# A change to a kernel

A Trainium2 kernel in raw Bass. Each change is traced through the code before it is run; then its result is given, and at the end why.

## The inputs

From the reference program:

~~~python
D_MODEL = 1024
BATCH = 1
SEQ = 128
DEPTH = 1
DEC_BATCH = 1
DEC_SEQ = 1024
PAST_LEN = 128
GRID_W = 64
CHUNK = 128
A_GROUPS = 4
A_GROUP_DIM = 128
A_WIDTH = A_GROUPS * A_GROUP_DIM
MLA_HEADS = 4
QK_NOPE = 128
QK_ROPE = 64
ROPE_DIM = QK_ROPE
V_DIM = 128
Q_RANK = 384
KV_RANK = 256
B_WIDTH = MLA_HEADS * V_DIM
Q_BLOCK = 128
ROPE_THETA = 10000.0
IN_COLS = 2 * A_WIDTH + Q_RANK + KV_RANK + ROPE_DIM
SPLITS = (A_WIDTH, 2 * A_WIDTH, 2 * A_WIDTH + Q_RANK, 2 * A_WIDTH + Q_RANK + KV_RANK)
MIX_WIDTH = A_WIDTH + B_WIDTH
N_KEYS = 128
N_EXPERTS = N_KEYS * N_KEYS
PEER_HEADS = 8
PEER_HALF = 128
PEER_QDIM = 2 * PEER_HALF
PEER_TOPK = 16
PEER_BLOCK = 128
ALPHA = (2.0 * DEPTH) ** 0.25
BETA = (8.0 * DEPTH) ** -0.25
EPS = 1e-6
kernel_name = "hybrid_diffusion_chunkmlp_mla_peer_step"
_drawn_inputs = setup_inputs
def setup_inputs(seed: int = 0) -> dict:
    key = jax.random.key(seed)
    ks = jax.random.split(key, 32)
    f32 = jnp.float32
    nrm = lambda k, shape, s: jax.random.normal(k, shape, f32) * s
    L, D = DEPTH, D_MODEL
    return {
        "x_prompt": nrm(ks[0], (BATCH, SEQ, D), 1.0),
        "x_sample": nrm(ks[1], (DEC_BATCH, DEC_SEQ, D), 1.0),
        "cache_ckv": nrm(ks[2], (DEC_BATCH, L, PAST_LEN, KV_RANK), 1.0),
        "cache_krope": nrm(ks[3], (DEC_BATCH, L, PAST_LEN, ROPE_DIM), 1.0),
        "c": nrm(ks[4], (DEC_BATCH, D), 1.0),
        "c_ctx": nrm(ks[5], (D,), 1.0),
        "w_mod": nrm(ks[6], (L, D, 6 * D), D ** -0.5),
        "b_mod": nrm(ks[7], (L, 6 * D), 0.01),
        "w_in": nrm(ks[8], (L, D, IN_COLS), D ** -0.5),
        "w_s": nrm(ks[9], (L, A_GROUPS, CHUNK, CHUNK), CHUNK ** -0.5),
        "b_s": 1.0 + nrm(ks[10], (L, A_GROUPS, CHUNK), 0.01),
        "g_q": 1.0 + nrm(ks[11], (L, Q_RANK), 0.01),
        "w_qb": nrm(ks[12], (L, Q_RANK, MLA_HEADS * (QK_NOPE + QK_ROPE)), Q_RANK ** -0.5),
        "g_kv": 1.0 + nrm(ks[13], (L, KV_RANK), 0.01),
        "w_kvb": nrm(ks[14], (L, KV_RANK, MLA_HEADS * (QK_NOPE + V_DIM)), KV_RANK ** -0.5),
        "w_o": nrm(ks[15], (L, MIX_WIDTH, D), BETA * MIX_WIDTH ** -0.5),
        "ln1_g": 1.0 + nrm(ks[16], (L, D), 0.01),
        "ln1_b": nrm(ks[17], (L, D), 0.01),
        "w_pq": nrm(ks[18], (L, D, PEER_HEADS * PEER_QDIM), D ** -0.5),
        "sub_keys": nrm(ks[19], (L, PEER_HEADS, 2, N_KEYS, PEER_HALF), PEER_HALF ** -0.5),
        "u_tab": nrm(ks[20], (L, N_EXPERTS, D), D ** -0.5),
        "v_tab": nrm(ks[21], (L, N_EXPERTS, D), BETA),
        "ln2_g": 1.0 + nrm(ks[22], (L, D), 0.01),
        "ln2_b": nrm(ks[23], (L, D), 0.01),
    }
def setup_inputs(seed=0):
    import zlib
    import numpy as np
    out = dict(_drawn_inputs(seed))
    spreads = {}
    factors = {'cache_ckv': 4.936,
     'cache_krope': 6.761,
     'b_s': 6.266,
     'g_q': 8.0,
     'g_kv': 5.393,
     'ln2_g': 5.634,
     'ln2_b': 5.816}
    for name, (base, spread) in spreads.items():
        noise = np.random.default_rng([zlib.crc32(name.encode()), seed]).standard_normal(out[name].shape)
        drawn = base * np.exp(spread * noise) if base else spread * noise
        out[name] = __import__('jax').numpy.asarray(drawn.astype(out[name].dtype))
    for name, factor in factors.items():
        out[name] = (out[name] * factor).astype(out[name].dtype)
    return out
~~~

## The kernel

This version passes the check below. Parts that the changes do not touch are left out, as marked.

~~~python
import itertools
import math
from contextlib import ExitStack
import numpy as np
import concourse.bass as bass
from concourse import mybir
F32 = mybir.dt.float32
F32R = mybir.dt.float32r
BF16 = mybir.dt.bfloat16
U32 = mybir.dt.uint32
ALU = mybir.AluOpType
ACT = mybir.ActivationFunctionType
AX = mybir.AxisListType
P = 128
D = 1024
DK = D // P
SEQ, DEC, PAST = 128, 1024, 128
T = SEQ + DEC
NT = T // P
G, GD = 4, 128
AW = G * GD
H, NOPE, ROPE, VD = 4, 128, 64, 128
# ... lines 23 to 26 left out
KT = NT + 1
NKS = (KT - 1) * P
CW = 384
SCALE = 1.0 / math.sqrt(NOPE + ROPE)
PH, NKEY, TOPK = 8, 128, 16
HS = 2 * PH
PAIRS = PH * TOPK
NE = NKEY * NKEY
# ... lines 35 to 42 left out
U = 8
SW = D + 2 * P
STILES = (6, 7, 8)
DENSE = ((3, 4, 5), (0, 1, 2))
LAST = NT - 1
NS = len(STILES)
ND = len(DENSE)
GRID = NE * CW
ZW = 1536
# ... lines 52 to 67 left out
        self.eng, self.sem, self.n = eng, sem, 0
# ... lines 69 to 76 left out
        self.eng, self.sem, self.n = eng, sem, 0
# ... lines 78 to 81 left out
def build(nc, a):
    es = ExitStack()
    used = set()
    def sb(stack, name, shape, dt=F32):
        return stack.enter_context(nc.sbuf_tensor(name, shape, dt))
    def sem(name):
        assert name not in used
        used.add(name)
        return es.enter_context(nc.semaphore(name))
# ... lines 91 to 97 stand in the diff
        modc = sb(es, "modc", [P, 6 * DK, 2])
        sp1 = sb(es, "sp1", [P, 2, DK, 2])
        silu = sb(es, "silu", [P, DK, 2])
        slots = sb(es, "slots", [P, NT, SW])
        carry = sb(es, "carry", [P, 2 * D])
        work = sb(es, "work", [P, 2 * DK * 512])
        first_in = [sem(f"f_{n}") for n in ("u0", "u1", "v0", "v1")]
        with ExitStack() as mid:
            big = sb(mid, "big", [P, KT * H * P * 2])
# ... lines 107 to 109 left out
            mixer_inputs(nc, a, sb, sem, PS, ident, modc, sp1, silu, slots, carry, work, big, krT, kT, vv, g_dram)
            placed = [sem(f"g_placed{d}") for d in range(len(DMA_TILES))]
            lists_of = middle(nc, a, sb, sem, PS, ident, modc, sp1, silu, slots, carry, work, first_in, big, krT, kT, vv, x1_dram, gate_dram, g_dram, placed)
        experts(nc, a, sb, sem, PS, slots, carry, work, first_in, lists_of, x1_dram, g_dram, gate_dram, placed)
def cells_of(g_dram, i):
    return g_dram[1][:, :] if i in DENSE[1] else g_dram[0][:, :, :, :].rearrange("c p k (t o) -> (c p k t) o", o=1)
def place(pool, slots, g_dram, placed, d, h, first=0, last=TOPK):
# ... lines 117 to 125 left out
def mixer_inputs(nc, a, sb, sem, PS, ident, modc, sp1, silu, slots, carry, work, big, krT, kT, vv, g_dram):
    with ExitStack() as c:
# ... lines 128 to 157 left out
        sd = sb(c, "sd", [P, G + 2])
        rs = sb(c, "rs", [P, G + 2])
        NJ, NM = 2 * DK, 4
        free = work[:, 4352:7424]
        sel = sb(c, "sel_a", [3, 2])
        flat = slots[:, :, :].rearrange("p n c -> p (n c)")
        wm = [tile[:, k * DK * 512:(k + 1) * DK * 512] for tile in (big, flat) for k in range(2)]
# ... lines 165 to 176 stand in the diff
        xl, x1l, rl = sem("a_x"), sem("a_xone"), sem("a_rot")
        h_ready, z_ready = sem("a_h"), sem("a_z")
        gelu_u, gelu_v, sq_q, sq_kv, sd_ready = (sem(f"a_{n}") for n in ("gu", "gv", "sqq", "sqkv", "sd"))
        chain, var_ready, v_std, lat_ready, gate_ready, mixed = (sem(f"a_{n}") for n in (
            "chain", "var", "vstd", "lat", "gate", "mixed"))
# ... lines 182 to 186 left out
        with nc.Block() as block:
            @block.sync
            def _(sp):
                sp.dma_start(cond[:, :, :], a["cond"]).then_inc(cl, 16)
                sp.dma_start(mrow[2:3, :, :], a["b_mod"]).then_inc(cl, 16)
                for ch in range(NM):
                    sp.dma_start(wm[ch], a["w_mod"][ch, :, :]).then_inc(ml[ch], 16)
                sp.dma_start(xt[:, :, :], a["xT"][0, :, :, :]).then_inc(xl, 16)
# ... lines 195 to 200 stand in the diff
                for dst, src in ((b_s, "b_s"), (g_q, "g_q"), (g_kv, "g_kv")):
                    sp.dma_start(dst[:, :], a[src]).then_inc(wl, 16)
                for dst, src in ((w_s, "w_s"), (w_qn, "w_qn"), (w_qr, "w_qr")):
                    sp.dma_start(dst[:, :, :], a[src]).then_inc(wl, 16)
# ... lines 205 to 214 left out
            def _(pool):
                pool.memset(ident[:, :], 0.0).then_inc(id0, 1)
                pool.wait_ge(id0, 1)
# ... lines 218 to 223 stand in the diff
                pool.memset(krT[0:ROPE, 1, :], 0.0).then_inc(zero_set, 1)
# ... lines 225 to 227 left out
                for b in range(NZ):
                    if b >= 4:
                        pool.wait_ge(zeroed[b % 4], b // 4 * 16)
                    at = b * P * ZW
                    pool.dma_start(g_dram[1][at:at + P * ZW, :].rearrange("(p c) o -> p (c o)", p=P),
                                   zero).then_inc(zeroed[b % 4], 16)
                for b in range(P // TB):
                    for part in range(4):
                        pool.wait_ge(zeroed[part], (NZ // 4 + b) * 16)
                        ks = slice(part * NKEY // 4, (part + 1) * NKEY // 4)
                        pool.dma_start(g_dram[0][ZB + b, :, ks, :].rearrange("p k t -> p (k t)"),
# ... lines 239 to 244 stand in the diff
                        o = out[:, part * ROPE:(part + 1) * ROPE].rearrange("p (a b f) -> p a b f", a=2, b=2)
# ... lines 246 to 249 left out
            def dve_tile(dve, i, m):
                ch = Count(dve, chain)
# ... lines 252 to 339 left out
            def act_tile(act, i, slot, first=False, last=False, end=False):
# ... lines 341 to 350 left out
                key = 0 if first else i * P + P
# ... lines 352 to 361 left out
                act.activation(vv[:, row, :], PS[6][:, :], ACT.Copy).then_inc(v_ev, 1)
                act.wait_ge(tra, i + 1)
                act.activation(flat[:, bass.ds(i * SW, 4 * P)].rearrange("p (g t) -> p g t", g=G), PS[5][:, :].rearrange("p (g t) -> p g t", g=G),
                               ACT.Copy).then_inc(ao_ev, 1)
                act.wait_ge(trq, i + 1)
                act.activation(flat[:, bass.ds(i * SW + D, 2 * P)].rearrange("p (h t) -> p h t", h=2), PS[7][:, 0:2 * P].rearrange("p (h t) -> p h t", h=2),
                               ACT.Copy).then_inc(qr_ev, 1)
            @block.scalar
            def _(act):
# ... lines 371 to 375 left out
                mod_h(act, 1, 1, 1, src=hT1)
                act.wait_ge(k_mm, 1)
                act.activation(kT[:, :, P:2 * P], PS[7][:, :].rearrange("p (h t) -> p h t", h=H),
# ... lines 379 to 384 stand in the diff
                act.dma_start(a["new_ckv"], ckv[:, :]).then_inc(stored, 16)
# ... lines 386 to 459 left out
            def _(pe):
# ... lines 461 to 463 left out
                def columns(ch):
                    pe.wait_ge(m_row, ch + 1)
                    for k in range(4):
                        at = 8 * ch + 2 * k
# ... lines 468 to 470 left out
                for ch in range(NM):
                    pe.wait_ge(ml[ch], 16)
# ... lines 473 to 475 left out
                    mm.then_inc(m_used, 1)
                    if ch:
                        columns(ch - 1)
                columns(NM - 1)
                pe.wait_ge(kl, 48)
# ... lines 481 to 486 stand in the diff
                finish(pe, 0)
# ... lines 488 to 495 left out
def middle(nc, a, sb, sem, PS, ident, modc, sp1, silu, slots, carry, work, first_in, big, krT, kT, vv, x1_dram, gate_dram, g_dram, placed):
    NH = NT * H
    NSLOT = NH + 8
    CAND = PAIRS + 8
# ... lines 500 to 506 stand in the diff
        if n <= H:
            if n < H:
                number("mod", 2 * n)
            if n:
                number("use", 2 * n - 1)
                if not 2 <= 2 * n - 1 < 6:
                    number("use2", 2 * n - 1)
            if n < H:
                number("mod", 2 * n + 1)
# ... lines 516 to 547 stand in the diff
        return n + b if n < H else H + 3 * (n - H) + b
    def width(n, b):
# ... lines 550 to 556 stand in the diff
        bo = sb(c, "bo", [P, H, P])
# ... lines 558 to 570 left out
        mv = sb(c, "mv1", [P, 2])
# ... lines 572 to 578 stand in the diff
        itb = sb(c, "itb", [P, HS, TOPK], BF16)
# ... lines 580 to 584 left out
        key = sb(c, "key", [P, HS, TOPK, TOPK], BF16)
        eq = sb(c, "eq", [P, HS, TOPK, TOPK], BF16)
# ... lines 587 to 599 left out
        flat = big[:, :]
# ... lines 601 to 609 left out
        NU, BU, UD = P // U, TB // U, 3
# ... lines 611 to 619 left out
        wr_in = [sem(f"b_wr{k}") for k in range(2)]
        free = [sem(f"b_free{k}") for k in range(2)]
        w_mm, const_in, x1_out, gate_out = (sem(f"b_{n}") for n in ("wmm", "const", "x1out", "gateout"))
        row_in, x_in = ([sem(f"b_{n}{k}") for k in range(2)] for n in ("rowin", "xin"))
        s_ready, m_part, m_max, b_ready, e_ev, r_sum, r_ready, t_ready, t_ev, av_ready, n_ready, bo_ev = (
            sem(f"b_{n}") for n in ("s", "mp", "mm", "b", "e", "rsum", "r", "t", "tev", "av", "n", "bo"))
        k_ready, sel_ready, sp_ready = (sem(f"b_{n}") for n in ("k16", "sel", "sp"))
        xa, ve_ready, sd_ready, x1_ready, chain = (sem(f"b_{n}") for n in ("xa", "ve", "sd", "x1", "chain"))
# ... lines 628 to 630 left out
        def emptied(*key):
            w = W[key]
            return free[w % 2], w // 2 + 1
        with nc.Block() as block:
            @block.sync
            def _(sp):
                def load(*key):
# ... lines 638 to 645 stand in the diff
                        sp.wait_ge(w_mm, W["turn", i - 2, 1] + 1)
                    sp.dma_start(xt[:, i % 2, :], a["x"][i * P:(i + 1) * P, :]).then_inc(x_in[i % 2], 16)
                for n in range(NSLOT):
                    i, h = divmod(n, H)
                    if n < H:
                        for k in range(2):
                            load("mod", 2 * n + k)
                            if 2 * n + k >= 2:
                                sp.wait_ge(w_mm, W[("use2" if ("use2", 2 * n + k - 2) in W else "use"), 2 * n + k - 2] + 1)
                            sp.dma_start(mrow[2:3, k, :], a["b_row"][2 * n + k:2 * n + k + 1, :]).then_inc(row_in[k], 16)
# ... lines 656 to 674 stand in the diff
                            load_x(i + 1)
                    if n == H:
                        for ch in (6, 7):
                            sp.wait_ge(*emptied("use", ch))
# ... lines 679 to 685 stand in the diff
                    sp.dma_start(work[:, (2 + k) * D:(3 + k) * D], a["v"][k, :, :]).then_inc(first_in[2 + k], 16)
                for b in range(len(ONE_HOT) * P // TB):
                    sp.wait_ge(st_ev, 2 * BU * (b + 1))
                    sp.dma_start(g_dram[0][AT + b, :, :, :], stage[:, b % 2, :, :]).then_inc(st_out[b % 2], 16)
# ... lines 690 to 709 left out
            def _(pe):
                def bank(*key):
                    w = W[key]
                    if w >= 2:
                        pe.wait_ge(free[w % 2], w // 2)
                    return PS[6 + w % 2]
                def weights(*key):
                    at = WEIGHTS.index(key)
                    pe.wait_ge(wr_in[at % 2], (at // 2 + 1) * 16)
                    return wr[:, at % 2, :]
                def mod(ch):
# ... lines 721 to 743 left out
                def mix(i, half):
                    if half == 0:
                        pe.wait_ge(bo_ev, H * (i + 1))
                    w, ps = weights("mix", i, half), bank("mix", i, half)
                    for k in range(DK):
                        left = slots[:, i, k * P:(k + 1) * P] if k < G else bo[:, k - G, :]
                        mm = pe.matmul(ps[:, :], left, w[:, k * 512:(k + 1) * 512], start=(k == 0), stop=(k == DK - 1))
                    mm.then_inc(w_mm, 1)
                def turn(i, half):
                    ps = bank("turn", i, half)
                    pe.wait_ge(x1_ready, i + 1)
                    for k in range(4):
                        at = (4 * half + k) * P
                        mm = pe.transpose(ps[:, k * P:(k + 1) * P], xt[:, i % 2, at:at + P], ident[:, :])
                    mm.then_inc(w_mm, 1)
                def back(i, half):
                    ps = bank("back", i, half)
                    for k in range(4):
# ... lines 762 to 786 stand in the diff
                    key0 = P if i else 0
                    for b in range(groups(n)):
# ... lines 789 to 792 left out
                        pe.matmul(PS[b][:, 0:w], slots[:, i, (G + h) * P:(G + h + 1) * P], kT[:, h, ks],
                                  start=True, stop=False)
                        at = DK * P + (h // 2) * P
                        pe.matmul(PS[b][:, 0:w], slots[:, i, at:at + P], krT[:, h % 2, ks],
                                  start=False, stop=True).then_inc(s_ready, 1)
                def turned(n, first, last):
                    for b in range(first, min(last, groups(n) if n < NH else 1)):
# ... lines 800 to 802 left out
                        if n and b == 0:
                            pe.wait_ge(n_ready, n)
# ... lines 805 to 823 left out
                def turn_ids(d):
                    for w in range(2):
                        at = DK * P + w * P
# ... lines 827 to 841 left out
                for n in range(NSLOT):
# ... lines 843 to 851 left out
                    if n <= H:
                        if n < H:
                            mod(2 * n)
# ... lines 855 to 858 left out
                        if n < H:
                            mod(2 * n + 1)
# ... lines 861 to 892 stand in the diff
                            turn_ids(d)
# ... lines 894 to 898 left out
            def _(act):
                def bank(*key):
                    w = W[key]
                    act.wait_ge(w_mm, w + 1)
                    return PS[6 + w % 2], free[w % 2]
                def row(ch):
                    ps, f = bank("mod", ch)
                    if ch >= 2:
                        last = W["use2", ch - 2] if ("use2", ch - 2) in W else W["use", ch - 2]
                        act.wait_ge(w_mm, last + 1)
                    act.activation(mrow[0:2, ch % 2, :], ps[0:2, :], ACT.Copy).then_inc(f, 1)
                def use(ch):
                    ps, f = bank("use", ch)
                    if 2 <= ch < 6:
                        act.activation(modc[:, 3 * DK + 4 * (ch - 2):3 * DK + 4 * (ch - 1), :],
                                       ps[:, 0:8].rearrange("p (k m) -> p k m", k=4), ACT.Copy).then_inc(f, 1)
# ... lines 915 to 917 left out
                    act.activation(to[0][:, sl], ps[:, :], ACT.Copy).then_inc(f, 1)
                    ps, f = bank("use2", ch)
                    act.activation(to[1][:, sl], ps[:, :], ACT.Copy).then_inc(f, 1)
                def modulate(i, half):
                    m = 1 if i else 0
                    ps, f = bank("turn", i, half)
                    if i == 0:
                        act.wait_ge(sp_ready, 1)
                    for k in range(4):
                        kk = 4 * half + k
                        ins = act.activation(slots[:, i, kk * P:(kk + 1) * P], ps[:, k * P:(k + 1) * P], ACT.Identity,
                                             bias=modc[:, 3 * DK + kk, m:m + 1], scale=sp1[:, 1, kk, m:m + 1])
                    ins.then_inc(f, 1)
# ... lines 931 to 944 stand in the diff
                        act.wait_ge(listed, 4 * (i - 1) + g + 1)
                    act.activation(s[:, 4 * g:4 * g + 4, :], ps[:, :].rearrange("p (l k) -> p l k", l=4),
                                   ACT.Copy).then_inc(f, 1)
                def spread(i, g):
                    n = 4 * i + g
                    act.wait_ge(key_in, n + 1)
                    if n == 0:
                        act.wait_ge(gate_out, 32)
                    if i:
                        act.wait_ge(decoded, i)
                    sl = slice(4 * g, 4 * g + 4)
                    act.activation(key[:, sl, :, :], itb[:, sl, :].rearrange("p l (k o) -> p l k o", o=1).to_broadcast(
                        [P, 4, TOPK, TOPK]), ACT.Copy).then_inc(key_out, 1)
                def exps(i):
                    act.wait_ge(e_in, i + 1)
                    act.activation(ex[:, :, :], fs[:, :, :], ACT.Exp).then_inc(e_out, 1)
# ... lines 961 to 992 left out
                def staged(n):
# ... lines 994 to 996 left out
                    for e in range(2):
                        f = 2 * n + e
                        act.wait_ge(sc_mm, f + 1)
                        at = (n % BU) * U + e * (U // 2)
                        act.activation(stage[:, b % 2, :, at:at + U // 2],
                                       PS[f % 4][:, :].rearrange("p (t i) -> p i t", t=U // 2),
                                       ACT.Copy).then_inc(st_ev, 1)
                def weighted(n):
# ... lines 1005 to 1008 left out
                    for k in range(UD, U):
                        ins = act.activation(cb[:, n % 2, k, :], e2[:, n % 2, k, :], ACT.Copy,
# ... lines 1011 to 1015 left out
                for n in range(NSLOT):
# ... lines 1017 to 1034 stand in the diff
                        norm(n)
                    if n <= H:
                        if n < H:
                            row(2 * n)
                        if n:
                            use(2 * n - 1)
# ... lines 1041 to 1063 stand in the diff
                    for x in slot_units[n]:
                        weighted(x)
# ... lines 1066 to 1069 left out
            def _(dve):
                ch = Chain(dve, chain)
# ... lines 1072 to 1086 left out
                def total(n):
# ... lines 1088 to 1090 left out
                    if n >= 2:
                        dve.wait_ge(n_ready, n - 1)
                    dve.reciprocal(ri[:, n % 2:n % 2 + 1], sm[:, :]).then_inc(r_ready, 1)
                    dve.wait_ge(r_ready, n + 1)
# ... lines 1095 to 1101 stand in the diff
                            dve.wait_ge(*emptied("use2", ch_))
                        dve.tensor_scalar(sp1[:, 1, :, :], modc[:, 4 * DK:5 * DK, :], 1.0, None,
                                          ALU.add).then_inc(sp_ready, 1)
                    for half in range(2):
                        w = W["mix", i, half]
                        dve.wait_ge(w_mm, w + 1)
                        sl = slice(half * 512, (half + 1) * 512)
                        dve.tensor_tensor(r[:, sl], gate[:, sl], PS[6 + w % 2][:, :], ALU.mult).then_inc(free[w % 2], 1)
                    for half in range(2):
                        w = W["mix", i, half]
                        dve.wait_ge(*emptied("mix", i, half))
# ... lines 1113 to 1127 left out
                def lists(i, g):
                    sl4 = range(4 * g, 4 * g + 4)
                    dve.wait_ge(*emptied("score", i, g))
                    if i and g == 0:
                        dve.wait_ge(key_out, 4 * i)
                    for half in range(2):
                        sl = slice(half * 8, half * 8 + 8)
                        for l in sl4:
                            ins = dve.max(top[:, l, sl], s[:, l, :])
                        ch.step(ins)
                        for l in sl4:
                            ins = dve.max_index(ti[:, l, sl], top[:, l, sl], s[:, l, :])
                        if half == 0:
                            ch.step(ins)
                            for l in sl4:
                                ins = dve.match_replace(s[:, l, :], top[:, l, sl], s[:, l, :], LOW)
                            ch.step(ins)
                    ins.then_inc(listed, 1)
                    dve.wait_ge(listed, 4 * i + g + 1)
                    dve.tensor_copy(itb[:, 4 * g:4 * g + 4, :], ti[:, 4 * g:4 * g + 4, :]).then_inc(key_in, 1)
                    pair = top[:, 4 * g:4 * g + 4, :].rearrange("p (h w) k -> p h w k", w=2)
                    dve.tensor_tensor(
                        cand[:, :, 0:PAIRS].rearrange("p h (a b) -> p h a b", b=TOPK),
                        pair[:, :, 0, 0:8].rearrange("p h (a o) -> p h a o", o=1).to_broadcast([P, 2, 8, TOPK]),
                        pair[:, :, 1, :].rearrange("p h (o b) -> p h o b", o=1).to_broadcast([P, 2, 8, TOPK]),
                        ALU.add)
                    ch.step(dve.tensor_tensor(cand[:, :, PAIRS:CAND], pair[:, :, 0, 8:TOPK],
                                              pair[:, :, 1, 0:1].to_broadcast([P, 2, 8]), ALU.add))
                    if i and g == 0:
                        dve.wait_ge(e_out, i)
                    for half in range(2):
                        sl = slice(half * 8, half * 8 + 8)
                        for h in range(2):
                            ins = dve.max(fs[:, 2 * g + h, sl], cand[:, h, :])
                        ch.step(ins)
                        for h in range(2):
                            ins = dve.max_index(fp[:, 2 * g + h, sl], fs[:, 2 * g + h, sl], cand[:, h, :])
                        ch.step(ins)
                        if half == 0:
                            for h in range(2):
                                ins = dve.match_replace(cand[:, h, :], fs[:, 2 * g + h, sl], cand[:, h, :], LOW)
                            ch.step(ins)
                def decode(i):
# ... lines 1171 to 1231 left out
                def one_hot(n):
# ... lines 1233 to 1236 left out
                    at = idxb[:, d, :, x * U:(x + 1) * U]
# ... lines 1238 to 1249 left out
                for n in range(NSLOT):
                    i, h = divmod(n, H)
                    if n < NH:
                        total(n)
                    if n + 1 < NH:
# ... lines 1255 to 1266 stand in the diff
                dve.wait_ge(const, 1)
# ... lines 1268 to 1272 left out
def experts(nc, a, sb, sem, PS, slots, carry, work, first_in, lists_of, x1_dram, g_dram, gate_dram, placed):
# ... lines 1274 to 1282 left out
    PIECES = {1 + 5 * x: divmod(x, 3) for x in range(3 * H + 4)}
# ... lines 1284 to 1290 left out
    with ExitStack() as c:
# ... lines 1292 to 1307 left out
        key = gate_0[:, :].bitcast(BF16).rearrange("p (l k s) -> p l k s", k=TOPK, s=TOPK)
# ... lines 1309 to 1331 left out
        ve = sb(c, "ve2", [P, 1])
        sd = sb(c, "sd2", [P, 1])
# ... lines 1334 to 1342 left out
        ROWS = ((ln_g, a["ln2_g"]), (ln_b, a["ln2_b"]), (gate_0[:, :], gate_dram[0, :, :]),
# ... lines 1344 to 1354 left out
        h_r, h_l, u_r, u_l, v_r, v_l = (sem(f"f_{n}") for n in ("hr", "hl", "ur", "ul", "vr", "vl"))
        a_mm, a_ev, c_f, c_r, c_l, v_mm, acc_read = (sem(f"f_{n}") for n in (
# ... lines 1357 to 1364 stand in the diff
            def _(sp):
                def load_x1(n):
                    if n:
                        sp.wait_ge(x1_used, n)
                    sp.dma_start(x1_of(n), x1_dram[NORM[n] * P:(NORM[n] + 1) * P, :]).then_inc(x1_in, 16)
                def store_y(n):
                    sp.wait_ge(y_ready, n + 1)
# ... lines 1372 to 1381 left out
                for g in range(GT):
# ... lines 1383 to 1406 left out
                    if NEt - 30 <= g < NEt - 10 and g % 5 == 0:
                        if g == NEt - 13:
                            sp.wait_ge(placed[3], PAIRS * 16)
                        dst, src = ROWS[(g - NEt + 30) // 5]
# ... lines 1411 to 1500 left out
            def gelu_pair(act, b):
                act.wait_ge(u_dot, 2 * b + 2)
                at = slice(2 * b % 8, 2 * b % 8 + 2)
# ... lines 1504 to 1508 left out
            def _(act):
# ... lines 1510 to 1518 left out
                def spread(half):
                    act.wait_ge(key_in, H * LAST + 2 * half + 2)
                    if half:
                        act.wait_ge(decoded, LAST + 1)
                    act.activation(key[:, :, :, :],
                                   itb[:, 8 * half:8 * half + 8, :].rearrange("p l (k o) -> p l k o", o=1).to_broadcast(
                                       [P, 8, TOPK, TOPK]), ACT.Copy).then_inc(key_out, 1)
                def exps():
                    act.wait_ge(e_in, LAST + 1)
                    act.activation(fs[:, :, :], fs[:, :, :], ACT.Exp).then_inc(e_out, 1)
                split_h(0)
                for g in range(-3, GT):
# ... lines 1531 to 1558 left out
                    if g - 1 in PIECES:
                        part, piece = PIECES[g - 1]
# ... lines 1561 to 1574 left out
            def _(dve):
# ... lines 1576 to 1740 left out
                for g in range(-3, GT):
# ... lines 1742 to 1763 left out
                    if g in PIECES:
                        part, piece = PIECES[g]
# ... lines 1766 to 1805 left out
def kernel(x_prompt, x_sample, cache_ckv, cache_krope, c, c_ctx, w_mod, b_mod, w_in, w_s, b_s,
# ... lines 1807 to 1826 left out
    arrays = {
# ... lines 1828 to 1839 left out
        "w_qn": rows(wqb[:, :, :NOPE].reshape(QR, -1), QK),
        "w_qr": rows(wqb[:, :, NOPE:].reshape(QR, -1), QK),
        "w_kn": rows(wkvb[:, :, :NOPE].reshape(KVR, -1), KK),
        "w_v": rows(wkvb[:, :, NOPE:].reshape(KVR, -1), KK),
        "cckT": rows(n["cache_ckv"][0, 0].T, KK),
        "ckrT": n["cache_krope"][0, 0].T,
        "rot": table,
# ... lines 1847 to 1853 stand in the diff
        "v": n["v_tab"][0].reshape(NE // P, P, D),
# ... lines 1855 to 1870 left out
~~~

## The check

Each version is built for the chip and then run in the instruction-level simulator with its race detector on. The run must end, and the outputs must be finite and agree with the reference within bounds. A version can fail by a data race, a semaphore race, a deadlock, NaN or inf, wrong values, a read of memory that it has not written, or a refusal by the build. The simulator fills memory that was never written with NaN and refuses most reads of bytes that still belong to an earlier tile.

## Change 1, to the kernel above

~~~diff
--- before.py
+++ after.py
@@ -91,7 +91,8 @@
     with es:
         x1_dram = nc.dram_tensor("x1_scratch", [T, D], F32, kind="Internal").ap()
         g_dram = [nc.dram_tensor("g_blocks", [CB, P, NKEY, TB], F32, kind="Internal").ap(),
-                  nc.dram_tensor("g_cells", [GRID, 1], F32, kind="Internal").ap()]
+                  nc.dram_tensor("g_cells", [GRID, 1], F32, kind="Internal").ap(),
+                  nc.dram_tensor("keys_scratch", [4, P, DK * 512], F32, kind="Internal").ap()]
         gate_dram = nc.dram_tensor("gate_scratch", [2, P, D], F32, kind="Internal").ap()
         PS = [es.enter_context(nc.psum_tensor(f"bank{b}", [P, 512], F32)) for b in range(8)]
         ident = sb(es, "ident", [P, P])
@@ -165,12 +166,19 @@
         hT1 = free[:, 0:D].rearrange("p (k t) -> p k t", k=DK)
         mrow = free[0:3, D:3 * D].rearrange("p (c d) -> p c d", c=NM)
         hs = [hT[:, :, :], hT1]
+        NPIECE = 8
+        piece = [flat[:, 8192:10240], big[:, 6144:8192]]
+        piece = [x.rearrange("p (l d) -> p l d", l=4) for x in piece]
+        folded = [flat[:, b * 2048:(b + 1) * 2048] for b in range(2)]
+        sub = big[:, 8192:10240].rearrange("p (l k) -> p l k", l=HS)
+        fold_out, fold_first = [None, sem("a_fold")], (16, 0)
         zero = free[:, D:D + ZW]
         junk = free[:, D + ZW:D + ZW + QR]
         zeroed = [sem(f"a_zero{k}") for k in range(4)]
         zero_set = sem("a_zset")
         cl, wl = sem("a_small"), sem("a_weights")
         ml = [sem(f"a_m{k}") for k in range(NM)]
+        fold_out[0] = ml[3]
         kl, zl = sem("a_kv"), [sem(f"a_in{n}") for n in range(len(Z))]
         silu_ready, m_used, m_row, m_cols, m_made, mod_ready, sel_ready, id0, id1 = (sem(f"a_{n}") for n in (
             "silu", "mused", "mrow", "mcols", "mmade", "mod", "sel", "id0", "id1"))
@@ -195,6 +203,7 @@
                 sp.dma_start(hT1, a["xT"][1, :, :, :]).then_inc(x1l, 16)
                 for dst, src in ((w_kn, "w_kn"), (cckT, "cckT"), (w_v, "w_v")):
                     sp.dma_start(dst[:, :, :], a[src]).then_inc(kl, 16)
+                sp.dma_start(sub[:, :, :], a["sub"]).then_inc(ml[2], 16)
                 for n, (at, w) in enumerate(Z):
                     sp.dma_start(w_in[:, :, at:at + w], a["w_in"][:, :, at:at + w]).then_inc(zl[n], 16)
                 sp.dma_start(rot[:, :, :], a["rot"][0, :, :, :]).then_inc(rl, 16)
@@ -218,6 +227,17 @@
                 pool.affine_select(out=ident[:, :], in_=ident[:, :], compare_op=ALU.not_equal, fill=1.0,
                                    base=0, pattern=[[-1, P]], channel_multiplier=1).then_inc(id1, 1)
                 pool.wait_ge(id1, 1)
+                for p in range(2):
+                    pool.wait_ge(m_used, 2)
+                    pool.dma_start(piece[p], a["w_pqT"][p, :, :].rearrange("p (l d) -> p l d", l=4)).then_inc(ml[p], 16)
+                for p in range(NPIECE):
+                    pool.wait_ge(m_row, NM + 4 * p + 4)
+                    g, half = divmod(p, 2)
+                    pool.dma_start(g_dram[2][g, :, half * 2048:(half + 1) * 2048], folded[p % 2]).then_inc(
+                        fold_out[p % 2], 16)
+                    if p + 2 < NPIECE:
+                        pool.dma_start(piece[p % 2], a["w_pqT"][p + 2, :, :].rearrange("p (l d) -> p l d", l=4)).then_inc(
+                            ml[p % 2], 16)
                 pool.wait_ge(mod_ready, 1)
                 pool.memset(krT[ROPE:P, 0, :], 0.0).then_inc(zero_set, 1)
                 pool.wait_ge(zero_set, 1)
@@ -239,6 +259,8 @@
                                        zero[:, 0:NKEY // 4 * TB]).then_inc(zeroed[part], 16)
                 for k in range(4):
                     pool.wait_ge(zeroed[k], (NZ // 4 + P // TB) * 16)
+                for k in range(2):
+                    pool.wait_ge(fold_out[k], fold_first[k] + NPIECE // 2 * 16)
             def rotate(dve, out, ps, heads):
                 for half in range(2):
                     for part in range(heads):
@@ -379,6 +401,13 @@
                                ACT.Copy).then_inc(k_ev, 1)
                 act.wait_ge(v_mm, 1)
                 act.activation(vv[:, 1, :], PS[6][:, :], ACT.Copy).then_inc(v_ev, 1)
+                for b in range(4 * NPIECE):
+                    p, k = divmod(b, 4)
+                    act.wait_ge(m_used, NM + b + 1)
+                    if k == 0 and p >= 2:
+                        act.wait_ge(fold_out[p % 2], fold_first[p % 2] + p // 2 * 16)
+                    act.activation(folded[p % 2][:, k * 512:(k + 1) * 512], PS[b % 4][:, :],
+                                   ACT.Copy).then_inc(m_row, 1)
                 act_gelu(act, 0)
                 act_tile(act, 0, 0, first=True)
                 act.wait_ge(lat_ready, 1)
@@ -481,6 +510,17 @@
                 pe.wait_ge(mod_ready, 1)
                 keys(pe, cckT)
                 values(pe, cckT)
+                pe.wait_ge(ml[2], 32)
+                for p in range(NPIECE):
+                    pe.wait_ge(ml[p % 2], (p // 2 + 2) * 16)
+                    for k in range(4):
+                        b = 4 * p + k
+                        pe.wait_ge(m_row, max(NM, NM + b - 3))
+                        for l in range(4):
+                            mm = pe.matmul(PS[b % 4][:, l * NKEY:(l + 1) * NKEY], piece[p % 2][:, l, k * P:(k + 1) * P],
+                                           sub[:, 4 * (p // 2) + l, :], start=True, stop=True)
+                        mm.then_inc(m_used, 1)
+                pe.wait_ge(m_row, NM + 4 * NPIECE)
                 project(pe, 0, 0, first=True)
                 project(pe, 1, 1)
                 pe.wait_ge(wl, nw * 16)
@@ -500,7 +540,7 @@
     W, WEIGHTS = {}, []
     def number(*key):
         W[key] = len(W)
-        if key[0] in ("mod", "mix", "query"):
+        if key[0] in ("mod", "mix", "score"):
             WEIGHTS.append(key)
     for n in range(NSLOT):
         i, h = divmod(n, H)
@@ -516,32 +556,24 @@
                 number("use", 2 * n)
                 if not 2 <= 2 * n < 6:
                     number("use2", 2 * n)
-        if h == 0:
-            if 0 <= i - 2 < NT:
-                number("score", i - 2, 1)
-            if 0 <= i - 1 < NT:
-                number("mix", i - 1, 0)
-                number("mix", i - 1, 1)
+        if h == 0 and 0 <= i - 1 < NT:
+            number("mix", i - 1, 0)
+            number("mix", i - 1, 1)
         if h == 1 and 0 <= i - 2 < NT:
-            number("query", i - 2, 2)
+            number("score", i - 2, 2)
         if h == 2:
-            if 0 <= i - 2 < NT:
-                number("score", i - 2, 2)
             if 0 <= i - 1 < NT:
                 number("turn", i - 1, 0)
                 number("turn", i - 1, 1)
             if 0 <= i - 2 < NT:
-                number("query", i - 2, 3)
+                number("score", i - 2, 3)
         if h == 3:
-            if 0 <= i - 2 < NT:
-                number("score", i - 2, 3)
             if i - 2 in STILES:
                 number("back", i - 2, 0)
                 number("back", i - 2, 1)
             if 0 <= i - 1 < NT:
-                number("query", i - 1, 0)
-                number("query", i - 1, 1)
                 number("score", i - 1, 0)
+                number("score", i - 1, 1)
     def groups(n):
         return 1 if n < H else 3
     def grp(n, b):
@@ -550,7 +582,6 @@
         return P if n < H else CW
     with ExitStack() as c:
         wr = work[:, :].rearrange("p (b c) -> p b c", b=2)
-        sub = sb(c, "sub", [P, HS, NKEY])
         pr = sb(c, "pr", [P, NKS])
         prT = sb(c, "prT", [P, NKS])
         on = sb(c, "on", [P, VD])
@@ -572,7 +603,6 @@
         ve = sb(c, "ve1", [P, 1])
         sd = sb(c, "sd1", [P, 1])
         rs = sb(c, "rs1", [P, 1])
-        qs = sb(c, "qs", [P, 2, 4, P])
         s = carry[:, :].rearrange("p (l k) -> p l k", l=HS)
         top = sb(c, "top", [P, HS, TOPK])
         ti = sb(c, "ti", [P, HS, TOPK], U32)
@@ -638,8 +668,8 @@
                     at = WEIGHTS.index(key)
                     if at >= 2:
                         sp.wait_ge(w_mm, W[WEIGHTS[at - 2]] + 1)
-                    name = {"mod": "w_mod2", "mix": "w_o", "query": "w_pq"}[key[0]]
-                    sp.dma_start(wr[:, at % 2, :], a[name][key[-1], :, :]).then_inc(wr_in[at % 2], 16)
+                    src = {"mod": a["w_mod2"], "mix": a["w_o"], "score": g_dram[2]}[key[0]]
+                    sp.dma_start(wr[:, at % 2, :], src[key[-1], :, :]).then_inc(wr_in[at % 2], 16)
                 def load_x(i):
                     if i >= 2:
                         sp.wait_ge(x1_out, (i - 1) * 16)
@@ -656,19 +686,18 @@
                     if n == 0:
                         for dst, src in ((ln_g, "ln1_g"), (ln_b, "ln1_b")):
                             sp.dma_start(dst[:, :], a[src]).then_inc(const_in, 16)
-                        sp.dma_start(sub[:, :, :], a["sub"]).then_inc(const_in, 16)
                         load_x(0)
                         load_x(1)
                     if h == 0 and 0 <= i - 1 < NT:
                         load("mix", i - 1, 0)
                         load("mix", i - 1, 1)
                     if h == 1 and 0 <= i - 2 < NT:
-                        load("query", i - 2, 2)
+                        load("score", i - 2, 2)
                     if h == 2 and 0 <= i - 2 < NT:
-                        load("query", i - 2, 3)
+                        load("score", i - 2, 3)
                     if h == 3 and 0 <= i - 1 < NT:
-                        load("query", i - 1, 0)
-                        load("query", i - 1, 1)
+                        load("score", i - 1, 0)
+                        load("score", i - 1, 1)
                         sp.wait_ge(x1_ready, i)
                         sp.dma_start(x1_dram[(i - 1) * P:i * P, :], xt[:, (i - 1) % 2, :]).then_inc(x1_out, 16)
                         if i + 1 < NT:
@@ -679,7 +708,7 @@
                             sp.wait_ge(*emptied("use2", ch))
                         for m in range(2):
                             sp.dma_start(gate_dram[m, :, :], gl[:, m, :]).then_inc(gate_out, 16)
-                sp.wait_ge(w_mm, W["query", LAST, 3] + 1)
+                sp.wait_ge(w_mm, W["score", LAST, 3] + 1)
                 for k in range(2):
                     sp.dma_start(work[:, k * D:(k + 1) * D].rearrange("p (k c) -> p k c", k=DK),
                                  a["u"][k, :, :, :]).then_inc(first_in[k], 16)
@@ -762,25 +791,14 @@
                         at = (4 * half + k) * P
                         mm = pe.transpose(ps[:, k * P:(k + 1) * P], slots[:, i, at:at + P], ident[:, :])
                     mm.then_inc(w_mm, 1)
-                def query(i, g):
+                def score(i, g):
                     if g == 0:
                         pe.wait_ge(*emptied("turn", i, 0))
                         pe.wait_ge(*emptied("turn", i, 1))
-                    w, ps = weights("query", i, g), bank("query", i, g)
-                    for l in range(4):
-                        for k in range(DK):
-                            at = (l * DK + k) * P
-                            mm = pe.matmul(ps[:, l * P:(l + 1) * P], w[:, at:at + P], slots[:, i, k * P:(k + 1) * P],
-                                           start=(k == 0), stop=(k == DK - 1))
-                    mm.then_inc(w_mm, 1)
-                def score(i, g):
-                    ps = bank("score", i, g)
-                    pe.wait_ge(*emptied("query", i, g))
-                    if i == 0 and g == 0:
-                        pe.wait_ge(const_in, 48)
-                    for l in range(4):
-                        mm = pe.matmul(ps[:, l * NKEY:(l + 1) * NKEY], qs[:, g % 2, l, :], sub[:, 4 * g + l, :],
-                                       start=True, stop=True)
+                    w, ps = weights("score", i, g), bank("score", i, g)
+                    for k in range(DK):
+                        mm = pe.matmul(ps[:, :], slots[:, i, k * P:(k + 1) * P], w[:, k * 512:(k + 1) * 512],
+                                       start=(k == 0), stop=(k == DK - 1))
                     mm.then_inc(w_mm, 1)
                 def dots(n):
                     i, h = divmod(n, H)
@@ -861,32 +879,24 @@
                             use(2 * n)
                             if not 2 <= 2 * n < 6:
                                 second(2 * n)
-                    if h == 0:
-                        if 0 <= i - 2 < NT:
-                            score(i - 2, 1)
-                        if 0 <= i - 1 < NT:
-                            mix(i - 1, 0)
-                            mix(i - 1, 1)
+                    if h == 0 and 0 <= i - 1 < NT:
+                        mix(i - 1, 0)
+                        mix(i - 1, 1)
                     if h == 1 and 0 <= i - 2 < NT:
-                        query(i - 2, 2)
+                        score(i - 2, 2)
                     if h == 2:
-                        if 0 <= i - 2 < NT:
-                            score(i - 2, 2)
                         if 0 <= i - 1 < NT:
                             turn(i - 1, 0)
                             turn(i - 1, 1)
                         if 0 <= i - 2 < NT:
-                            query(i - 2, 3)
+                            score(i - 2, 3)
                     if h == 3:
-                        if 0 <= i - 2 < NT:
-                            score(i - 2, 3)
                         if i - 2 in STILES:
                             back(i - 2, 0)
                             back(i - 2, 1)
                         if 0 <= i - 1 < NT:
-                            query(i - 1, 0)
-                            query(i - 1, 1)
                             score(i - 1, 0)
+                            score(i - 1, 1)
                     if n == NH + 2:
                         pe.wait_ge(routed, max(ONE_HOT) + 1)
                         for d in range(len(ONE_HOT)):
@@ -931,14 +941,6 @@
                 def back(i, half):
                     ps, f = bank("back", i, half)
                     act.activation(slots[:, i, half * 512:(half + 1) * 512], ps[:, :], ACT.Copy).then_inc(f, 1)
-                def query(i, g):
-                    ps, f = bank("query", i, g)
-                    n = 4 * i + g
-                    if n >= 2:
-                        p = ("score", (n - 2) // 4, (n - 2) % 4)
-                        act.wait_ge(w_mm, W[p] + 1)
-                    act.activation(qs[:, g % 2, :, :], ps[:, :].rearrange("p (l t) -> p l t", l=4),
-                                   ACT.Copy).then_inc(f, 1)
                 def score(i, g):
                     ps, f = bank("score", i, g)
                     if i:
@@ -1017,18 +1019,15 @@
                     i, h = divmod(n, H)
                     if n <= NH:
                         turned(n)
-                    if 0 <= n - 2 * H - 1 < LAST * H:
-                        spread(*divmod(n - 2 * H - 1, H))
-                    if h == 0 and i >= 3:
-                        exps(i - 3)
+                    if 0 <= n - 2 * H < LAST * H:
+                        spread(*divmod(n - 2 * H, H))
+                    if h == 3 and 0 <= i - 2 < LAST:
+                        exps(i - 2)
                     if h == 1 and 0 <= i - 1 < NT:
                         root(i - 1)
-                    if h == 2:
-                        if 0 <= i - 2 < NT:
-                            score(i - 2, 2)
-                        if 0 <= i - 1 < NT:
-                            modulate(i - 1, 0)
-                            modulate(i - 1, 1)
+                    if h == 2 and 0 <= i - 1 < NT:
+                        modulate(i - 1, 0)
+                        modulate(i - 1, 1)
                     if n + 1 < NH:
                         exp(n + 1)
                     if n < NH:
@@ -1041,23 +1040,17 @@
                         if n < H:
                             row(2 * n + 1)
                             use(2 * n)
-                    if h == 0 and 0 <= i - 2 < NT:
-                        score(i - 2, 1)
                     if h == 1 and 0 <= i - 2 < NT:
-                        query(i - 2, 2)
+                        score(i - 2, 2)
                     if h == 2 and 0 <= i - 2 < NT:
-                        query(i - 2, 3)
+                        score(i - 2, 3)
                     if h == 3:
-                        if 0 <= i - 2 < NT:
-                            score(i - 2, 3)
                         if i - 2 in STILES:
                             back(i - 2, 0)
                             back(i - 2, 1)
                         if 0 <= i - 1 < NT:
-                            query(i - 1, 0)
-                        if 0 <= i - 1 < NT:
-                            query(i - 1, 1)
                             score(i - 1, 0)
+                            score(i - 1, 1)
                     if n == NH + 2:
                         for d in range(len(ONE_HOT)):
                             ids_row(d)
@@ -1095,7 +1088,7 @@
                 def residual_in(i):
                     gate = gate_s[:, :] if i else gate_p
                     if i == 0:
-                        dve.wait_ge(const_in, 48)
+                        dve.wait_ge(const_in, 32)
                         for ch_ in range(6):
                             dve.wait_ge(*emptied("use", ch_))
                         for ch_ in range(2):
@@ -1255,12 +1248,12 @@
                         highest(n + 1)
                     if h == 1 and 0 <= i - 1 < NT:
                         residual_out(i - 1)
-                    if h == 0 and i >= 3:
-                        decode(i - 3)
+                    if h == 3 and 0 <= i - 2 < LAST:
+                        decode(i - 2)
                     if h == 0 and i - 1 == LAST:
                         residual_in(LAST)
-                    if 0 <= i - 2 < LAST:
-                        lists(i - 2, h)
+                    if 0 <= n + 1 - 2 * H < LAST * H:
+                        lists(*divmod(n + 1 - 2 * H, H))
                     if h == 0 and 0 <= i - 1 < LAST:
                         residual_in(i - 1)
                 dve.wait_ge(av_ready, NH)
@@ -1357,8 +1350,8 @@
             "amm", "aev", "cf", "cr", "cl", "vmm", "accr"))
         u_dot, s_gelu, c_mul, v_done = (sem(f"f_{n}") for n in ("udot", "sgelu", "cmul", "vdone"))
         sum_mm, sc_ready, half_ready = (sem(f"f_{k}") for k in ("summm", "scale", "half"))
-        chain, r_ready, x1_used, ve_ready, sd_ready, n_ready, y_mul, y_ready = (sem(f"f_{n}") for n in (
-            "chain", "r", "x1u", "ve", "sd", "n", "ym", "y"))
+        chain, x1_used, ve_ready, sd_ready, n_ready, y_mul, y_ready = (sem(f"f_{n}") for n in (
+            "chain", "x1u", "ve", "sd", "n", "ym", "y"))
         A, ACC = PS[0:2], PS[2:8]
         with nc.Block() as block:
             @block.sync
@@ -1847,7 +1840,7 @@
         "w_o": n["w_o"][0].reshape(DK, P, 2, 512).transpose(2, 1, 0, 3).reshape(2, P, DK * 512),
         "ln1_g": every_row(n["ln1_g"][0]),
         "ln1_b": every_row(n["ln1_b"][0]),
-        "w_pq": n["w_pq"][0].reshape(DK, P, 4, 4, P).transpose(2, 1, 3, 0, 4).reshape(4, P, 4 * DK * P),
+        "w_pqT": n["w_pq"][0].reshape(2, 512, 4, 4, P).transpose(2, 0, 4, 3, 1).reshape(8, P, 4 * 512),
         "sub": n["sub_keys"][0].reshape(HS, NKEY, P).transpose(2, 0, 1),
         "uv": np.concatenate([n["u_tab"][0], n["v_tab"][0]], axis=1),
         "u": n["u_tab"][0].reshape(NE // P, P, DK, P).transpose(0, 3, 2, 1),
~~~

### Trace

1. Hunks in order.
   - `g_dram` gains a third entry, `keys_scratch` [4, P, 4096].
   - The mixer adds `piece`, `folded` and `sub`, laid on `flat` and `big`. It adds one semaphore, `a_fold`, and makes `fold_out[0]` the existing `ml[3]`.
   - SP loads `sub` with `ml[2]` += 16.
   - Pool loads eight pieces (`ml[0]`, `ml[1]`) and stores eight folded halves (`fold_out`). At the end of its program it waits for the stores.
   - ACT adds 32 copies of banks 0..3 into `folded`, counted on `m_row`. PE adds 32 groups of four matmuls, counted on `m_used`.
   - `middle` drops `query`, `qs` and its own `sub`. `score` now takes its weights from `g_dram[2]`. W numbering, SP loads, and the PE, ACT and DVE schedules move, and `const_in` goes from 48 to 32.
   - `experts` drops `r_ready`. The host gives `w_pqT` in place of `w_pq`.

2. Addresses, in fp32 columns. `big` has 10*4*128*2 = 10240 and `flat` has 9*1280 = 11520. `wm[0]`, `wm[1]` are `big` 0..4095 and 4096..8191; `wm[2]`, `wm[3]` are `flat` 0..4095 and 4096..8191. `piece[0]` is `flat` 8192..10239, `piece[1]` is `big` 6144..8191 (inside `wm[1]`), `sub` is `big` 8192..10239, and `folded` is `flat` 0..4095 (`wm[2]`). All are in bounds. Whether a left-out tile shares `big` above 8192 is not visible.

3. Is the algebra right? `w_pqT` is (group, half, d, l, row). The matmul has `piece[..][:, l, k*P:(k+1)*P]` as lhsT [d, 128 rows of D] and `sub[:, 4*g+l, :]` as rhs [d, 128 keys]. Its output is [row, key] at column l*128. The store puts (half*4 + k)*512 + l*128 + key, and `score` reads `w[:, k*512:(k+1)*512]` against `slots[:, i, k*P:(k+1)*P]`, output [token, l*128+key]. This equals the old query followed by score up to rounding. Each output of 512 fp32 fits one bank.

4. Piece loads. Pool waits `m_used` >= 2 before the first loads, so PE has passed `ml[0]` and `ml[1]` at 16 and finished with `wm[1]`. PE waits (p//2+2)*16: p=0 and 1 need 32, p=2 needs 48, p=7 needs 80; increments total 16 + 4*16 = 80. The load of p+2 follows `m_row` >= NM+4p+4, where ACT has copied all four groups of p, so PE has finished reading that piece. These waits are exact.

5. Banks. Group b waits `m_row` >= max(4, b+1): b=4 needs 5, the copy of b=0; b=31 needs 32, the copy of b=27. ACT waits `m_used` >= 5+b. The final PE wait is 36, equal to 4+32. No bank of the added groups is rewritten before its copy.

6. `ml[3]` as `fold_out[0]`. The first store waits `m_row` >= 8, which lies behind PE's `ml[3]` >= 16. ACT at p=2 needs 32, p=4 needs 48, p=6 needs 64; the end needs 80. `fold_out[1]` runs 16, 32, 48, 64. These close.

7. `ml[2]`. SP issues `sp.dma_start(wm[ch], ...).then_inc(ml[ch], 16)` for ch=2, then `wm[3]`, `xt`, `hT1`, three `kl` loads, then `sp.dma_start(sub[:, :, :], a["sub"]).then_inc(ml[2], 16)`. Does anything hold `sub` until `wm[2]` has landed? The printed stretch of SP has no wait between them. PE still does `pe.wait_ge(ml[ch], 16)` for ch=2. So two transfers, 32 increments in all, are in flight against a wait for 16. The Trainium skill's DMA page states that completion is not FIFO per issuing engine, and that two DMAs in flight sharing one semaphore can let a wait pass early. The sixteen can be any mixture from `wm[2]` and `sub`; PE could then read `wm[2]` before it has landed. The later `pe.wait_ge(ml[2], 32)` is a full total and sound, but it does not repair the earlier wait at 16. This is a wait that different increments can meet.

8. Do the other users show the same form? `kl` is waited at 48, its total, and `wl` at `nw * 16`; `x_in` and `zl` have one semaphore per slot or piece; the piece loads are held by `m_used` and `m_row`. Only `ml[2]` has an early partial wait with a second transfer unheld.

9. Last stores against `flat`. Store p=6 reads `flat` 0..2047 and p=7 reads 2048..4095. ACT's waits on `fold_out` cover stores 0 to 5 only. ACT then runs `act_tile(act, 0, 0, first=True)`, which writes `flat[:, bass.ds(i * SW, 4 * P)]`, columns 0..511, and 1024..1279. Is p=6 known to have finished reading? The only wait for it is at the end of Pool's program, and no other engine's added code waits for its count on `fold_out`. Left-out unchanged lines cannot name the new `a_fold` or wait for 80 on `ml[3]`, whose total was 16 before the change, and a Pool memset after the issue shows issue only. Tile 0's write against store p=6 is therefore unordered, and so are tiles 1 to 3 against p=7 where they overlap. This second fault is a data race, later than step 7.

10. Do the folds deadlock? PE reaches them after `mod_ready`, `keys` and `values`. ACT has waited `k_mm` and `v_mm`, both earlier in PE. Pool's first fold store needs ACT's copies and comes before its krT memsets. No printed wait of PE or ACT ahead of the folds needs those memsets. No cycle shows.

11. `middle` schedule. At n=7 (i=1, h=3) SP, PE and ACT handle score(0,0) and (0,1); DVE runs `lists(0,0)`. Groups 1, 2, 3 follow at n=8, 9, 10; score(0,2) is at n=9, score(0,3) at n=10. `spread(0,g)` runs at n=8..11. `decode(0)` and `exps(0)` are at n=11, DVE's decode standing before `lists(1,0)`. Numbering and call order agree, for example mix, then score 2, turns, score 3, back, score 0 and 1. The modulation waits formerly in `query` are now in `score` at g=0. `const_in` has two loads left, giving 32.

12. Scratch reads in `middle` come after the mixer block, at whose end Pool waited for all eight stores. `sub` in `big` is only read by the folds, so its later reuse is harmless. Semaphores: one new, `f_r` removed.

13. Weighing. The arithmetic, bank reuse and new schedule hold. The earliest fault is PE's wait for 16 on `ml[2]`, which either of two unordered SP transfers can feed on every schedule. The unheld final fold stores give a data race afterwards. The forecast is a semaphore race at `ml[2]`; the data race is next should the detector take SP transfers as ordered.

Verdict before the run: it fails with a semaphore race (chance of passing: 9 in 100).

### Result

The version failed with a semaphore race.

~~~text
SemaphoreRace: PE (I-766) waits for semaphore $114 a_m2 >= 16, which can be met by SP (I-56) (incremented it to 16) and also by SP (I-63) (incremented it to 32): on hardware the wait may pass after either.
~~~

## Trying a fix

Step 7: PE (I-766) waits for `a_m2` >= 16; SP (I-56) is `wm[2]`, SP (I-63) is `sub`. A wait before `sub` must order them without a new semaphore. Step 9's open stores also need PE to wait before `project`, ahead of all tile 0 results.

~~~diff
--- before.py
+++ after.py
@@ -204,4 +204,5 @@
                 for dst, src in ((w_kn, "w_kn"), (cckT, "cckT"), (w_v, "w_v")):
                     sp.dma_start(dst[:, :, :], a[src]).then_inc(kl, 16)
+                sp.wait_ge(ml[2], 16)
                 sp.dma_start(sub[:, :, :], a["sub"]).then_inc(ml[2], 16)
                 for n, (at, w) in enumerate(Z):
@@ -522,4 +523,6 @@
                         mm.then_inc(m_used, 1)
                 pe.wait_ge(m_row, NM + 4 * NPIECE)
+                for k in range(2):
+                    pe.wait_ge(fold_out[k], fold_first[k] + NPIECE // 2 * 16)
                 project(pe, 0, 0, first=True)
                 project(pe, 1, 1)
~~~

The `sub` increment now follows the sixteen that PE counts, so it cannot stand in for them. PE's waits for 80 on `ml[3]` and 64 on `a_fold` equal their totals, and the last stores depend only on ACT's copies, so no new cycle shows. No semaphore is added. The remaining risk lies in left-out lines: another tile on `big` above column 8192, or a wait for Pool's later memsets ahead of the folds. A pass is likely. Chance of passing: 77 in 100.

The patched version stopped with an error in the simulator.

~~~text
RuntimeError: Attempt to update semaphore #112 a_m0 in software dma but it must start at 0 and instead its value is 16
~~~

### A second try, on top of the first

The first fault is gone, and one that it hid shows. The simulator reaches Pool's first piece load, issued after PE's first `m_used` counts, and refuses `a_m0` at 16: SP's load of `wm[0]` brought it there, and a software DMA's semaphore must start at 0. The change's `.then_inc(ml[p], 16)` set this off. `ml[1]` and `ml[3]`, the latter as `fold_out[0]`, repeat the slip; `a_fold` starts at 0. A repair can use semaphores which only Pool's DMAs raise. `zeroed` has them without adding to the semaphore total: entries 0 and 1 serve pieces, entry 2 serves the even stores. Four increments of 16 put each at 64, so the zero fill's waits need that offset, and Pool must await all stores before filling.

~~~diff
--- before.py
+++ after.py
@@ -172,5 +172,6 @@
         folded = [flat[:, b * 2048:(b + 1) * 2048] for b in range(2)]
         sub = big[:, 8192:10240].rearrange("p (l k) -> p l k", l=HS)
-        fold_out, fold_first = [None, sem("a_fold")], (16, 0)
+        fold_out, fold_first = [None, sem("a_fold")], (0, 0)
+        zero_first = (NPIECE // 2 * 16, NPIECE // 2 * 16, NPIECE // 2 * 16, 0)
         zero = free[:, D:D + ZW]
         junk = free[:, D + ZW:D + ZW + QR]
@@ -179,5 +180,5 @@
         cl, wl = sem("a_small"), sem("a_weights")
         ml = [sem(f"a_m{k}") for k in range(NM)]
-        fold_out[0] = ml[3]
+        fold_out[0] = zeroed[2]
         kl, zl = sem("a_kv"), [sem(f"a_in{n}") for n in range(len(Z))]
         silu_ready, m_used, m_row, m_cols, m_made, mod_ready, sel_ready, id0, id1 = (sem(f"a_{n}") for n in (
@@ -231,5 +232,5 @@
                 for p in range(2):
                     pool.wait_ge(m_used, 2)
-                    pool.dma_start(piece[p], a["w_pqT"][p, :, :].rearrange("p (l d) -> p l d", l=4)).then_inc(ml[p], 16)
+                    pool.dma_start(piece[p], a["w_pqT"][p, :, :].rearrange("p (l d) -> p l d", l=4)).then_inc(zeroed[p], 16)
                 for p in range(NPIECE):
                     pool.wait_ge(m_row, NM + 4 * p + 4)
@@ -239,5 +240,7 @@
                     if p + 2 < NPIECE:
                         pool.dma_start(piece[p % 2], a["w_pqT"][p + 2, :, :].rearrange("p (l d) -> p l d", l=4)).then_inc(
-                            ml[p % 2], 16)
+                            zeroed[p % 2], 16)
+                for k in range(2):
+                    pool.wait_ge(fold_out[k], fold_first[k] + NPIECE // 2 * 16)
                 pool.wait_ge(mod_ready, 1)
                 pool.memset(krT[ROPE:P, 0, :], 0.0).then_inc(zero_set, 1)
@@ -249,5 +252,5 @@
                 for b in range(NZ):
                     if b >= 4:
-                        pool.wait_ge(zeroed[b % 4], b // 4 * 16)
+                        pool.wait_ge(zeroed[b % 4], zero_first[b % 4] + b // 4 * 16)
                     at = b * P * ZW
                     pool.dma_start(g_dram[1][at:at + P * ZW, :].rearrange("(p c) o -> p (c o)", p=P),
@@ -255,12 +258,10 @@
                 for b in range(P // TB):
                     for part in range(4):
-                        pool.wait_ge(zeroed[part], (NZ // 4 + b) * 16)
+                        pool.wait_ge(zeroed[part], zero_first[part] + (NZ // 4 + b) * 16)
                         ks = slice(part * NKEY // 4, (part + 1) * NKEY // 4)
                         pool.dma_start(g_dram[0][ZB + b, :, ks, :].rearrange("p k t -> p (k t)"),
                                        zero[:, 0:NKEY // 4 * TB]).then_inc(zeroed[part], 16)
                 for k in range(4):
-                    pool.wait_ge(zeroed[k], (NZ // 4 + P // TB) * 16)
-                for k in range(2):
-                    pool.wait_ge(fold_out[k], fold_first[k] + NPIECE // 2 * 16)
+                    pool.wait_ge(zeroed[k], zero_first[k] + (NZ // 4 + P // TB) * 16)
             def rotate(dve, out, ps, heads):
                 for half in range(2):
@@ -514,5 +515,5 @@
                 pe.wait_ge(ml[2], 32)
                 for p in range(NPIECE):
-                    pe.wait_ge(ml[p % 2], (p // 2 + 2) * 16)
+                    pe.wait_ge(zeroed[p % 2], (p // 2 + 1) * 16)
                     for k in range(4):
                         b = 4 * p + k
~~~

Every semaphore of these Pool transfers now starts at 0. PE's piece waits run 16 to 64, ACT's store waits 16 to 48, and the closing waits are 64. Later zero-fill increments follow all the increments that these waits count. No semaphore is added. The risks are a left-out use of `zeroed` with old counts, an overlap on `big`, or a left-out wait for the krT memsets ahead of the folds. The code up to the first piece load has run, the folds have not. Chance of passing: 74 in 100.

The patched version passed the check.

The run confirms the waits, the counts and the build; the patched version was not run on a chip. The patch cures both reported faults but adds more order than needed. PE's `project` waits for the last stores although step 9's hazard begins only at ACT's tile 0 writes: the first try's "need PE to wait before `project`" is too strong, since a wait in ACT ahead of those writes would order them too. The try's "all stores before filling" is too wide: "entry 2 serves the even stores", so odd ones on `a_fold` need no such wait. That only Pool raises `zeroed` was a guess at left-out lines.

## Why change 1 failed

The rule is in the first message: a wait must not be one that different unordered increments can meet. Before the change each `ml[ch]` had one transfer, so 16 was its total.

`sp.wait_ge(ml[2], 16)` orders the `sub` increments after the ones that PE's wait counts, which makes them safe for a wait for at least a count.

The second rule is in the simulator's message: a semaphore must be at 0 when a software DMA first raises it. The Trainium skill's DMA page likewise asks for a dedicated semaphore that is 0 at its first DMA use. Before the change Pool's printed transfers in the mixer raised `zeroed`, and SP's raised `ml`.

On a chip, the shared `ml[2]` could do harm: by the DMA page some of the 16 SDMA engines may have finished both transfers while another has not finished `wm[2]`, and PE would multiply by stale weights (not run).

The trace in hindsight. The forecast was right, and step 7 decided it. The result settles step 13's doubt whether the detector takes SP transfers as ordered: for the increments of these two on `ml[2]` it does not.

Steps 4 and 6 counted the waits on `ml[0]`, `ml[1]` and `ml[3]` correctly, but did not ask whether Pool may raise a semaphore that SP had already raised. The first try's run refused that at `a_m0`; it kept the folds from being tested until the last try.

Step 9's data race was not reported by any run, but the printed lines support it: ACT's waits on `fold_out` cover stores 0 to 5, and `act_tile(act, 0, 0, first=True)` writes columns of store p=6. In the patched version PE waits for 64 on both `fold_out` semaphores before `project`; that this stands ahead of every write to those columns is likely, since parts of the tile code are left out.

Steps 2, 9 and 10 rested partly on left-out lines: tiles above 8192 in `big`, other waits, the deadlock check. The passing run bears out steps 2 and 10 for the patched version.

To carry over. When a change adds a DMA to a semaphore that already has a wait below the new total, check that the new transfer is issued only after that wait, or after the increments which it counts. Being later on the same issuing queue is not enough. Check too which engine issues the DMA: a software DMA from Pool needs a semaphore that is still at 0 when it first raises it.
